# A change to a kernel

A Trainium2 kernel in Tile. Each change is traced through the code before it is run; then its result is given, and at the end why.

## The inputs

From the reference program:

~~~python
D_MODEL = 2048
BATCH = 1
SEQ = 256
DEPTH = 2
CTX_LEN = 256
GRID_W = 64
MIX_WIDTH = D_MODEL
F_GROUPS = 4
F_WIDTH = MIX_WIDTH // 4
F_GDIM = F_WIDTH // F_GROUPS
POOL_WINDOWS = (2, 4, 8, 16)
P_GROUPS = len(POOL_WINDOWS)
P_WIDTH = MIX_WIDTH // 4
P_GDIM = P_WIDTH // P_GROUPS
RET_WIDTH = MIX_WIDTH // 2
RET_HEADS = 8
RET_DK = RET_WIDTH // RET_HEADS
RET_CHUNK = 128
N_BRANCH = 3
ROPE_BASE = 10000.0
EPS = 1e-6
F_X_OFF = 0
F_G_OFF = F_X_OFF + F_WIDTH
P_X_OFF = F_G_OFF + F_WIDTH
P_G_OFF = P_X_OFF + P_WIDTH
R_Q_OFF = P_G_OFF + P_WIDTH
R_K_OFF = R_Q_OFF + RET_WIDTH
R_V_OFF = R_K_OFF + RET_WIDTH
R_G_OFF = R_V_OFF + RET_WIDTH
MG_OFF = R_G_OFF + RET_WIDTH
IN_WIDTH = MG_OFF + N_BRANCH * D_MODEL
kernel_name = "hybrid_fourier_pool_retention_dit"
_drawn_inputs = setup_inputs
def setup_inputs(seed: int = 0) -> dict:
    key = jax.random.key(seed)
    ks = jax.random.split(key, 20)
    f32 = jnp.float32
    D = D_MODEL
    def nrm(k, shape, scale):
        return jax.random.normal(k, shape, f32) * scale
    base_decay = (5.0 + jnp.arange(RET_HEADS, dtype=f32)) * math.log(2.0)
    return {
        "x": nrm(ks[0], (BATCH, SEQ, D), 1.0),
        "c": nrm(ks[1], (BATCH, D), 1.0),
        "ctx": nrm(ks[2], (BATCH, CTX_LEN, D), 1.0),
        "c_ctx": nrm(ks[3], (D,), 1.0),
        "w_ada": nrm(ks[4], (DEPTH, D, 3 * D), D ** -0.5),
        "b_ada": nrm(ks[5], (DEPTH, 3 * D), 0.01),
        "norm_g": 1.0 + nrm(ks[6], (DEPTH, D), 0.02),
        "w_in": nrm(ks[7], (DEPTH, D, IN_WIDTH), D ** -0.5),
        "w_fourier": nrm(ks[8], (DEPTH, F_GROUPS, F_GDIM, F_GDIM), F_GDIM ** -0.5),
        "w_pool": nrm(ks[9], (DEPTH, P_GROUPS, P_GDIM, P_GDIM), P_GDIM ** -0.5),
        "pool_scale": 1.0 + nrm(ks[10], (DEPTH, P_WIDTH), 0.02),
        "ret_decay_logit": base_decay[None, None, :] + nrm(ks[11], (DEPTH, 2, RET_HEADS), 0.1),
        "w_up_fourier": nrm(ks[12], (DEPTH, F_WIDTH, D), F_WIDTH ** -0.5),
        "w_up_pool": nrm(ks[13], (DEPTH, P_WIDTH, D), P_WIDTH ** -0.5),
        "w_up_ret": nrm(ks[14], (DEPTH, RET_WIDTH, D), RET_WIDTH ** -0.5),
        "w_out": nrm(ks[15], (DEPTH, D, D), D ** -0.5),
        "final_norm_g": 1.0 + nrm(ks[16], (D,), 0.02),
    }
def setup_inputs(seed=0):
    import zlib
    import numpy as np
    out = dict(_drawn_inputs(seed))
    spreads = {}
    factors = {'b_ada': 3.219, 'norm_g': 2.99, 'pool_scale': 7.593, 'final_norm_g': 2.909}
    for name, (base, spread) in spreads.items():
        noise = np.random.default_rng([zlib.crc32(name.encode()), seed]).standard_normal(out[name].shape)
        drawn = base * np.exp(spread * noise) if base else spread * noise
        out[name] = __import__('jax').numpy.asarray(drawn.astype(out[name].dtype))
    for name, factor in factors.items():
        out[name] = (out[name] * factor).astype(out[name].dtype)
    return out
~~~

## The kernel

This version passes the check below.

~~~python
import math
from collections import deque
from contextlib import ExitStack
import numpy as np
import concourse.bass as bass
import concourse.tile as tile
from concourse import mybir
from concourse._compat import with_exitstack
F32 = mybir.dt.float32
F32R = mybir.dt.float32r
BF16 = mybir.dt.bfloat16
AF = mybir.ActivationFunctionType
ALU = mybir.AluOpType
AX = mybir.AxisListType
PSUM = bass.MemoryType.PSUM
P = 128
D = 2048
KT = D // P
DEPTH = 2
NTOK = 512
SEQ = 256
HEADS = 8
DK = 128
EPS = 1e-6
QSCALE = DK ** -0.5
C_FX, C_FG, C_PX, C_PG = 0, 512, 1024, 1536
C_Q, C_K, C_V, C_RG, C_MG = 2048, 3072, 4096, 5120, 6144
V_BADA = 0
V_G = V_BADA + DEPTH * 48
V_PS = V_G + DEPTH * KT
V_C = V_PS + DEPTH * 4
V_LG = V_C + KT * 2
V_N = V_LG + DEPTH * 16
@with_exitstack
def hybrid_kernel(ctx: ExitStack, tc: tile.TileContext, a: dict, out: bass.AP):
    nc = tc.nc
    V, S, T, G = nc.vector, nc.scalar, nc.tensor, nc.gpsimd
    n_name = [0]
    def nm(s):
        n_name[0] += 1
        return f"{s}_{n_name[0]}"
    const = ctx.enter_context(tc.tile_pool(name="const", bufs=1))
    st = ctx.enter_context(tc.tile_pool(name="st", bufs=1))
    hm = ctx.enter_context(tc.tile_pool(name="hm", bufs=2 * KT))
    sm = ctx.enter_context(tc.tile_pool(name="sm", bufs=8))
    accp = ctx.enter_context(tc.tile_pool(name="accp", bufs=5, space=PSUM))
    mxp = ctx.enter_context(tc.tile_pool(name="mxp", bufs=3, space=PSUM))
    def acc():
        return accp.tile([P, 512], F32, tag="acc", name=nm("acc"))
    def mx():
        return mxp.tile([P, 512], F32, tag="mx", name=nm("mx"))
    def gen(dtype=F32):
        return gp.tile([P, 512], dtype, tag="g", name=nm("g"))
    def hmt(dtype=F32R):
        return hm.tile([P, 512], dtype, tag="hm", name=nm("hm"))
    ident = const.tile([P, P], F32, name="ident")
    vec = const.tile([P, V_N], F32, name="vec")
    nc.sync.dma_start(out=vec, in_=a["vecs"])
    nc.gpsimd.dma_start(out=ident, in_=a["c_ident"])
    cw = const.tile([P, 4], F32, name="cw")
    nc.gpsimd.dma_start(out=cw, in_=a["c_w"])
    ones = const.tile([P, P], F32, name="ones")
    V.memset(ones, 1.0)
    ones_r = const.tile([P, P], F32R, name="ones_r")
    S.activation(ones_r, ones, AF.Copy)
    epst = const.tile([P, 1], F32, name="epst")
    V.memset(epst, EPS)
    sc = const.tile([P, KT, 2], F32, name="sc")
    S.activation(sc.rearrange("p k s -> p (k s)"), vec[:, V_C:V_C + 2 * KT], AF.Silu)
    b1 = const.tile([P, DEPTH, KT], F32, name="b1")
    for l in range(DEPTH):
        o = V_BADA + 48 * l + 16
        V.tensor_scalar(b1[:, l, :], vec[:, o:o + KT], 1.0, None, op0=ALU.add)
    lg = const.tile([P, DEPTH, 2, 8], F32, name="lg")
    wst = const.tile([P, DEPTH, 2, 2, 8], F32, name="wst")
    def decay_constants():
        nlg = DEPTH * 16
        lgx = vec[:, V_LG:V_LG + nlg]
        lgf = lg.rearrange("p l d h -> p (l d h)")
        def tiny(name):
            return sm.tile([P, nlg], F32, tag="tiny", name=nm(name))
        t_abs, t_e, t_d, t_s, t_s2, t_p = (tiny("t") for _ in range(6))
        V.tensor_scalar(t_abs, lgx, -1.0, None, op0=ALU.mult)
        V.tensor_tensor(t_abs, t_abs, lgx, op=ALU.max)
        yield
        S.activation(t_e, t_abs, AF.Exp, scale=-1.0)
        yield
        V.tensor_scalar(t_d, t_e, 2.0, None, op0=ALU.add)
        V.reciprocal(t_d, t_d)
        yield
        V.tensor_tensor(t_s, t_e, t_d, op=ALU.mult)
        yield
        V.tensor_tensor(t_s2, t_s, t_s, op=ALU.mult)
        yield
        V.tensor_scalar(t_p, t_s2, 2.0 / 17.0, 2.0 / 15.0, op0=ALU.mult, op1=ALU.add)
        for c in (13, 11, 9, 7, 5, 3, 1):
            V.tensor_tensor(t_p, t_p, t_s2, op=ALU.mult)
            yield
            V.tensor_scalar(t_p, t_p, 2.0 / c, None, op0=ALU.add)
            yield
        V.tensor_tensor(t_p, t_p, t_s, op=ALU.mult)
        yield
        V.tensor_scalar(lgf, lgx, 0.0, None, op0=ALU.min)
        V.tensor_tensor(lgf, lgf, t_p, op=ALU.subtract)
        yield
        for l in range(DEPTH):
            for t in range(2):
                for d in range(2):
                    V.tensor_scalar(wst[:, l, t, d, :], lg[:, l, d, :], cw[:, 2 * t + d:2 * t + d + 1], None, op0=ALU.mult)
        wstf = wst.rearrange("p l t d h -> p (l t d h)")
        S.activation(wstf, wstf, AF.Exp)
        yield
        V.tensor_scalar(wstf, wstf, QSCALE, None, op0=ALU.mult)
    gs = [const.tile([P, KT, 2], F32, name=f"gs{l}") for l in range(DEPTH)]
    sh = [const.tile([P, KT, 2], F32, name=f"sh{l}") for l in range(DEPTH)]
    def mm3(ps, A, B, first, last):
        (ah, al), (bh, bl) = A, B
        T.matmul(ps, ah, bh, start=first, stop=False)
        T.matmul(ps, ah, bl, start=False, stop=False)
        T.matmul(ps, al, bh, start=False, stop=last)
    def wview(name, l, c0, width):
        return a[name][l].rearrange("(k p) c -> p k c", p=P)[:, :, c0:c0 + width]
    bg = deque()
    class Steps:
        def __init__(self):
            self.q, self.now, self.free = deque(), 0.0, 0.0
        def append(self, fn, gap=2.0, after=5.0):
            self.q.append((fn, gap, self.now + after))
        def passed(self, us):
            self.now += us
            while self.q and self.now >= max(self.free, self.q[0][2]):
                fn, gap, ready = self.q.popleft()
                self.free = max(self.free, ready) + gap
                fn()
        def flush(self):
            while self.q:
                self.q.popleft()[0]()
    mix = Steps()
    class Block:
        def __init__(self, wsrc, nkt, width, units, act, done, before=None, keep=None):
            self.wsrc, self.nkt, self.width, self.units, self.act, self.done = wsrc, nkt, width, units, act, done
            self.before, self.keep = before, keep
            self.ps = None
        def load(self, k0):
            if self.keep and self.keep[k0] is not None:
                return None
            raw = st.tile([P, 2, 512], F32, tag="raw", bufs=4, name=nm("raw"))
            nc.sync.dma_start(out=raw[:, :, 0:self.width], in_=self.wsrc[:, k0:k0 + 2, :])
            return raw
        def split(self, k0, raw):
            if raw is None:
                return self.keep[k0]
            if self.keep is None:
                hi = st.tile([P, 2, 512], F32R, tag="whi", bufs=3, name=nm("whi"))
                lo = st.tile([P, 2, 512], F32R, tag="wlo", bufs=3, name=nm("wlo"))
                w = self.width
                S.activation(hi[:, :, 0:w], raw[:, :, 0:w], AF.Copy)
                V.tensor_tensor(lo[:, :, 0:w], raw[:, :, 0:w], hi[:, :, 0:w].bitcast(F32), op=ALU.subtract)
                return [(hi[:, kk, :], lo[:, kk, :]) for kk in range(2)]
            parts = []
            for kk in range(2):
                hi, lo = hmt(), gen(F32R)
                S.activation(hi, raw[:, kk, :], AF.Copy)
                V.tensor_tensor(lo, raw[:, kk, :], hi.bitcast(F32), op=ALU.subtract)
                parts.append((hi, lo))
            self.keep[k0] = parts
            return parts
        def products(self, k0, w):
            last = k0 + 2 == self.nkt
            if k0 == 0:
                if self.before:
                    self.before()
                self.ps = [None] * len(self.units)
            for u, (kind, c0, t0, n) in enumerate(self.units):
                if k0 == 0:
                    self.ps[u] = acc()
                ps = self.ps[u][:, 0:n]
                for kk in range(2):
                    kt = k0 + kk
                    wh, wl = w[kk]
                    if kind == "T":
                        mm3(ps, self.act(kt, t0, P), (wh[:, c0:c0 + n], wl[:, c0:c0 + n]), kt == 0, last and kk == 1)
                    else:
                        mm3(ps, (wh[:, c0:c0 + P], wl[:, c0:c0 + P]), self.act(kt, t0, n), kt == 0, last and kk == 1)
                if last:
                    self.done(u, self.ps[u])
                mix.passed(6 * n / 2400)
    def stream(blocks):
        chunks = [(b, k0) for b in blocks for k0 in range(0, b.nkt, 2)]
        n = len(chunks)
        raws, parts = {}, {}
        def ahead(i):
            if i < n:
                raws[i] = chunks[i][0].load(chunks[i][1])
        def prepare(i):
            if i < n:
                parts[i] = chunks[i][0].split(chunks[i][1], raws.pop(i))
        for i in range(4):
            ahead(i)
        for i in range(2):
            prepare(i)
        yield
        for i in range(n):
            prepare(i + 2)
            ahead(i + 4)
            chunks[i][0].products(chunks[i][1], parts.pop(i))
            if i % 8 in (1, 3, 5, 6, 7) and bg:
                bg.popleft()()
    h = [None] * KT
    with tc.tile_pool(name="start", bufs=1) as sp:
        sc32 = sp.tile([P, KT, 32], F32, tag="sc32", name="sc32")
        V.memset(sc32, 0.0)
        V.tensor_copy(sc32[:, :, 0:2], sc)
        wada = a["w_ada"][0].rearrange("(k p) c -> p k c", p=P)
        NF = 3
        width = 512 + NF * P
        wa, w0, wsp = {}, {}, []
        def load_ada(kb):
            for i in range(2):
                for q in range(2):
                    n = 2 * kb + (i if q else 0)
                    tag, bufs = (("raw", 4) if n % 3 < 2 else ("bgraw", 2)) if i == q else (("whi", 3) if i else ("wlo", 3))
                    w = st.tile([P, 2, 512], F32, tag=tag, bufs=bufs, name=nm("wa")).rearrange("p a (b c) -> p (a b) c", c=P)
                    nc.sync.dma_start(out=w, in_=wada[:, 8 * q:8 * q + 8, i * D + kb * P:i * D + (kb + 1) * P])
                    wa[kb, i, q] = w
        def load_first(kb):
            raw = sp.tile([P, 2, width], F32, tag="w0", bufs=2, name=nm("w0"))
            nc.sync.dma_start(out=raw[:, :, 0:512], in_=wview("w_in", 0, C_V, 512)[:, kb:kb + 2, :])
            nc.sync.dma_start(out=raw[:, :, 512:], in_=wview("w_in", 0, C_RG, NF * P)[:, kb:kb + 2, :])
            w0[kb], w0[kb + 1] = raw[:, 0, :], raw[:, 1, :]
        def first_products(kb, units):
            (whi, wlo), (hh, hl) = wsp[kb], h[kb]
            first, last = kb == 0, kb == KT - 1
            for u in units:
                if u < 4:
                    ts_ = slice(u * P, (u + 1) * P)
                    mm3(v0_acc[u], (hh[:, ts_], hl[:, ts_]), (whi[:, 0:512], wlo[:, 0:512]), first, last)
                else:
                    cs_ = slice(512 + (u - 4) * P, 512 + (u - 3) * P)
                    mm3(rg_acc[u - 4], (whi[:, cs_], wlo[:, cs_]), h[kb], first, last)
        def ada(kb):
            both = mx()
            ps = both[:, 0:2 * P]
            for i in range(2):
                for kt in range(KT):
                    g4 = kt % 4
                    T.matmul(ps[32 * g4:32 * g4 + 32, i * P:(i + 1) * P], sc32[:, kt, :], wa[kb, i, kt // 8][:, kt % 8, :],
                             start=kt < 4, stop=kt >= KT - 4, tile_position=(0, 32 * g4))
            asb = sp.tile([P, 2 * P], F32, tag="asb", bufs=2, name=nm("asb"))
            V.tensor_copy(asb, ps)
            return both[:, 2 * P:], asb
        decays = decay_constants()
        load_ada(0)
        xn = []
        for t in range(4):
            src = a["ctx"] if t < 2 else a["x"]
            xt = [hmt(F32) for _ in range(4)]
            for j in range(4):
                nc.sync.dma_start(out=xt[j], in_=src[0, (t % 2) * P:(t % 2 + 1) * P, 512 * j:512 * j + 512])
            xn.append(xt)
        load_first(0)
        load_ada(1)
        xnT = sp.tile([P, KT, 512], F32, tag="xnT", name="xnT")
        def normalize(t):
            ss = sm.tile([P, 4], F32, tag="sst", name=nm("ss"))
            for j in range(4):
                junk = sp.tile([P, 512], BF16, tag="junk", bufs=2, name=nm("junk"))
                S.activation(junk, xn[t][j], AF.Square, accum_out=ss[:, j:j + 1])
            rs = sm.tile([P, 1], F32, tag="rs", name=nm("rs"))
            V.tensor_reduce(rs, ss, axis=AX.X, op=ALU.add)
            S.activation(rs, rs, AF.Sqrt, scale=1.0 / D, bias=epst)
            V.reciprocal(rs, rs)
            for j in range(4):
                V.tensor_scalar(xn[t][j], xn[t][j], rs, None, op0=ALU.mult)
        def transposed_in(t):
            for q4 in range(4):
                pt = mx() if q4 % 2 else acc()
                for i in range(4):
                    T.transpose(pt[:, i * P:(i + 1) * P], xn[t][q4][:, i * P:(i + 1) * P], ident)
                eng = V.tensor_copy if q4 == 1 else S.copy
                eng(xnT[:, 4 * q4:4 * q4 + 4, t * P:(t + 1) * P], pt.rearrange("p (k c) -> p k c", k=4))
        started = ada(0)
        for t in range(5):
            if t < 4:
                normalize(t)
            if t:
                transposed_in(t - 1)
        v0_acc = [acc() for _ in range(4)]
        rg_acc = [acc(), mx(), mx()]
        for kb in range(KT):
            if kb % 2 == 0 and kb + 2 < KT:
                load_first(kb + 2)
            if kb + 2 < KT:
                load_ada(kb + 2)
            pst, asb = started if kb == 0 else ada(kb)
            if kb:
                first_products(kb - 1, range(2))
            for i in range(2):
                T.transpose(pst[:, i * P:(i + 1) * P], asb[:, i * P:(i + 1) * P], ident)
            red = sm.tile([P, 2, 2], F32, tag="red", name=nm("red"))
            V.tensor_reduce(red, pst.rearrange("p (i g r) -> p i r g", i=2, g=4)[:, :, 0:2, :], axis=AX.X, op=ALU.add)
            V.tensor_scalar(sh[0][:, kb, :], red[:, 0, :], vec[:, V_BADA + kb:V_BADA + kb + 1], None, op0=ALU.add)
            V.tensor_scalar(gs[0][:, kb, :], red[:, 1, :], b1[:, 0, kb:kb + 1], vec[:, V_G + kb:V_G + kb + 1], op0=ALU.add, op1=ALU.mult)
            h32 = sp.tile([P, 512], F32, tag="h32", bufs=2, name=nm("h32"))
            for s in range(2):
                V.tensor_scalar(h32[:, s * SEQ:(s + 1) * SEQ], xnT[:, kb, s * SEQ:(s + 1) * SEQ],
                                gs[0][:, kb, s:s + 1], sh[0][:, kb, s:s + 1], op0=ALU.mult, op1=ALU.add)
            hh, hl = hmt(), hmt()
            S.activation(hh, h32, AF.Copy)
            V.tensor_tensor(hl, h32, hh.bitcast(F32), op=ALU.subtract)
            h[kb] = (hh, hl)
            whi = sp.tile([P, width], F32R, tag="w0h", bufs=3, name=nm("w0h"))
            wlo = sp.tile([P, width], F32R, tag="w0l", bufs=3, name=nm("w0l"))
            S.activation(whi, w0[kb], AF.Copy)
            V.tensor_tensor(wlo, w0[kb], whi.bitcast(F32), op=ALU.subtract)
            wsp.append((whi, wlo))
            if kb:
                first_products(kb - 1, range(2, 4 + NF))
            for _ in range(2):
                next(decays, None)
        first_products(KT - 1, range(4 + NF))
        for _ in decays:
            pass
    gp = ctx.enter_context(tc.tile_pool(name="gp", bufs=38))
    g = gen
    def split(src, n=512, new=gen):
        if n <= 256:
            both = new(F32R)
            hh, hl = both[:, 0:256], both[:, 256:]
        else:
            hh, hl = new(F32R), new(F32R)
        S.activation(hh[:, 0:n], src[:, 0:n], AF.Copy)
        V.tensor_tensor(hl[:, 0:n], src[:, 0:n], hh[:, 0:n].bitcast(F32), op=ALU.subtract)
        return hh, hl
    gates = {}
    def bg_chunk(l, cols, vecs, finish):
        accs, raws = {}, {}
        todo = [(ci, c0, k0) for ci, c0 in enumerate(cols) for k0 in range(0, KT, 2)]
        def load(i):
            if i < len(todo):
                _, c0, k0 = todo[i]
                raws[i] = st.tile([P, 2, 512], F32, tag="bgraw", bufs=2, name=nm("bgraw"))
                nc.gpsimd.dma_start(out=raws[i], in_=wview("w_ada", l, c0, 512)[:, k0:k0 + 2, :])
        def unit(i):
            ci, _, k0 = todo[i]
            def run():
                if i == 0:
                    load(0)
                load(i + 1)
                raw = raws.pop(i)
                for kk in range(2):
                    for v in vecs:
                        s = sc[:, k0 + kk, v:v + 1]
                        if k0 + kk == 0:
                            accs[ci, v] = st.tile([P, 512], F32, tag="bga", bufs=4, name=nm("bga"))
                            V.tensor_scalar(accs[ci, v], raw[:, kk, :], s, None, op0=ALU.mult)
                        else:
                            V.scalar_tensor_tensor(accs[ci, v], raw[:, kk, :], s, accs[ci, v], op0=ALU.mult, op1=ALU.add)
            return run
        bg.extend(unit(i) for i in range(len(todo)))
        bg.append(lambda: None)
        bg.append(lambda: mix.append(lambda: finish(accs)))
    def bg_gate(l, j, vecs):
        c0 = 2 * D + 512 * j
        def finish(accs):
            bt = g()
            nc.gpsimd.dma_start(out=bt, in_=a["b_ada"][l, c0:c0 + 512].partition_broadcast(P))
            parts = {v: split(accs[0, v]) for v in vecs}
            def total(v):
                ps = mx()
                for i, part in enumerate(parts[v]):
                    T.matmul(ps, ones_r, part, start=i == 0, stop=i == 1)
                gt = g()
                V.tensor_tensor(gt, ps, bt, op=ALU.add)
                gates[l, v, j] = gt
            for v in vecs:
                mix.append(lambda v=v: total(v))
        bg_chunk(l, [c0], vecs, finish)
    def bg_mod(l, j):
        def finish(accs):
            ps = mx()
            for i in range(2):
                for v in range(2):
                    q = 2 * i + v
                    T.matmul(ps[32 * q:32 * q + 32, :], ones[:, 0:32], accs[i, v], start=True, stop=True, tile_position=(0, 32 * q))
            sb = g()
            V.tensor_copy(sb, ps)
            def spread():
                pt = mx()
                for i in range(4):
                    T.transpose(pt[:, i * P:(i + 1) * P], sb[:, i * P:(i + 1) * P], ident)
                vw = pt.rearrange("p (k i v r) -> p k i v r", k=4, i=2, v=2)
                ks = slice(4 * j, 4 * j + 4)
                o = V_BADA + 48 * l + 4 * j
                V.tensor_tensor(sh[l][:, ks, :], vw[:, :, 0, :, 0], vec[:, o:o + 4].unsqueeze(2).to_broadcast([P, 4, 2]), op=ALU.add)
                V.tensor_tensor(gs[l][:, ks, :], vw[:, :, 1, :, 0], b1[:, l, ks].unsqueeze(2).to_broadcast([P, 4, 2]), op=ALU.add)
                og = V_G + KT * l + 4 * j
                V.tensor_tensor(gs[l][:, ks, :], gs[l][:, ks, :], vec[:, og:og + 4].unsqueeze(2).to_broadcast([P, 4, 2]), op=ALU.mult)
            mix.append(spread)
        bg_chunk(l, [512 * j, D + 512 * j], (0, 1), finish)
    xres, h1 = {}, {}
    def layer(l):
        last = l == DEPTH - 1
        tok0, ntok = (0, NTOK) if not last else (SEQ, SEQ)
        seqs = (0, 1) if not last else (1,)
        tiles = (0, 1, 2, 3) if not last else (2, 3)
        blocks = []
        def hact(kt, t0, n):
            if l == 0:
                return tuple(x[:, t0:t0 + n] for x in h[kt])
            s, o = divmod(t0, SEQ)
            return tuple(x[:, o:o + n] for x in h1[kt, s])
        def flat(tiles_):
            return lambda kt, t0, n: tuple(x[:, t0:t0 + n] for x in tiles_[kt])
        def tblock(c0, tls, done):
            blocks.append(Block(wview("w_in", l, c0, 512), KT, 512, [("T", 0, t * P, 512) for t in tls], hact, lambda u, ps: done(tls[u], ps)))
        def fblock(c0, n, done):
            blocks.append(Block(wview("w_in", l, c0, n * P), KT, n * P, [("F", i * P, tok0, ntok) for i in range(n)], hact, done))
        def start_at_block(fn):
            i = len(blocks)
            def attach():
                old = blocks[i].before
                blocks[i].before = (lambda: (old(), fn())) if old else fn
            later.append(attach)
        later = []
        def silu(ps):
            o = g()
            S.activation(o[:, 0:ntok], ps[:, 0:ntok], AF.Silu)
            return o
        def evac(ps):
            o = g()
            S.copy(o, ps)
            return o
        cst = {}
        def retention_constants():
            for n in ("rope", "dpos", "dneg", "dcr"):
                cst[n] = g()
                nc.gpsimd.dma_start(out=cst[n], in_=a["c_" + n])
        rope_r = {}
        def rope_a(src, t):
            rope4 = cst["rope"].rearrange("p (t k c) -> p t k c", t=2, k=2)
            o, r2 = src[t], g()
            pv = o.rearrange("p (h f x c) -> p h f x c", h=4, f=2, x=2)
            rv = r2.rearrange("p (h f x c) -> p h f x c", h=4, f=2, x=2)
            sv = rope4[:, t - 2, 1, :].rearrange("p (f x c) -> p f x c", f=2, x=2)
            for x in range(2):
                G.tensor_tensor(rv[:, :, :, x, :], pv[:, :, :, 1 - x, :], sv[:, :, x, :].unsqueeze(1).to_broadcast([P, 4, 2, 32]), op=ALU.mult)
            rope_r[t] = r2
        def rope_b(src, t):
            rope4 = cst["rope"].rearrange("p (t k c) -> p t k c", t=2, k=2)
            o = src[t]
            ov = o.rearrange("p (h c) -> p h c", h=4)
            V.tensor_tensor(ov, ov, rope4[:, t - 2, 0, :].unsqueeze(1).to_broadcast([P, 4, P]), op=ALU.mult)
            V.tensor_tensor(o, o, rope_r.pop(t), op=ALU.add)
        silu_r, o_r, y_r = {}, {}, {}
        def gated(hd):
            if hd in silu_r and hd in o_r:
                yt, sr = o_r.pop(hd), silu_r.pop(hd)
                def product():
                    V.tensor_tensor(yt[:, 0:ntok], yt[:, 0:ntok], sr[:, 0:ntok], op=ALU.mult)
                def parts():
                    y_r[hd] = split(yt, ntok)
                mix.append(product, gap=0.8, after=0)
                mix.append(parts, gap=0.8, after=0)
        class Half:
            def __init__(self, half):
                self.half = half
                self.v, self.k, self.q = {}, {}, {}
                self.kT, self.qT, self.st, self.dec, self.at = {}, {}, {}, {}, {}
                self.osb, self.sq = {}, {}
            def v_done(self, t, ps):
                self.v[t] = evac(ps)
            def k_done(self, t, ps):
                self.k[t] = evac(ps)
                if t == 3:
                    for t2 in (2, 3):
                        mix.append(lambda t2=t2: rope_a(self.k, t2), gap=0.8, after=2.0)
                    mix.append(lambda: self.decayed(0), gap=1.6)
                    for t2 in (2, 3):
                        mix.append(lambda t2=t2: rope_b(self.k, t2), gap=1.0)
                    mix.append(lambda: (self.state(0), self.decayed(1)), gap=1.6)
                    for hh in range(4):
                        mix.append(lambda hh=hh: self.heads_T(self.k, (0, 1, 2, 3), self.kT, hh))
                    mix.append(lambda: self.state(1))
                    if last:
                        self.queue_heads()
            def q_done(self, t, ps):
                self.q[t] = evac(ps)
                if t == 3:
                    for t2 in (2, 3):
                        mix.append(lambda t2=t2: rope_a(self.q, t2), gap=1.2, after=2.0)
                    for t2 in (2, 3):
                        mix.append(lambda t2=t2: rope_b(self.q, t2), gap=1.0)
                    for hh in range(4):
                        mix.append(lambda hh=hh: self.heads_T(self.q, tiles, self.qT, hh))
                    if not last:
                        self.queue_heads()
            def queue_heads(self):
                for hh in range(4):
                    mix.append(lambda hh=hh: self.decays_a(hh), gap=1.0)
                for hh in range(4):
                    mix.append(lambda hh=hh: self.decays_b(hh), gap=1.0)
                for hh in range(5):
                    if hh < 4:
                        mix.append(lambda hh=hh: self.scores(hh))
                    if hh:
                        mix.append(lambda hh=hh: self.attend(hh - 1))
                    if hh > 1:
                        mix.append(lambda hh=hh: self.squares(hh - 2), gap=1.0)
                mix.append(lambda: self.squares(3), gap=1.0)
                for hh in range(4):
                    mix.append(lambda hh=hh: self.norm_a(hh))
                for hh in range(4):
                    mix.append(lambda hh=hh: self.norm_b(hh))
            def heads_T(self, src, tls, dst, hd):
                n = len(tls) * P
                pt = mx()
                for i, t in enumerate(tls):
                    T.transpose(pt[:, i * P:(i + 1) * P], src[t][:, hd * P:(hd + 1) * P], ident)
                dst[hd] = g()
                S.copy(dst[hd][:, 0:n], pt[:, 0:n])
            def decayed(self, d):
                self.kd = []
                for t in range(2):
                    o = g()
                    V.tensor_tensor(o.rearrange("p (h c) -> p h c", h=4), self.k[t].rearrange("p (h c) -> p h c", h=4),
                                    wst[:, l, t, d, 4 * self.half:4 * self.half + 4].unsqueeze(2).to_broadcast([P, 4, P]), op=ALU.mult)
                    self.kd.append(o)
            def state(self, d):
                ps = mx()
                for hh in range(4):
                    c = slice(hh * P, (hh + 1) * P)
                    for t in range(2):
                        T.matmul(ps[:, c], self.kd[t][:, c], self.v[t][:, c], start=t == 0, stop=t == 1)
                self.st[d] = evac(ps)
            def decays_a(self, hh):
                hd = 4 * self.half + hh
                lf, lb = lg[:, l, 0, hd:hd + 1], lg[:, l, 1, hd:hd + 1]
                E, qd = g(), g()
                V.tensor_scalar(E, cst["dpos"], lf, None, op0=ALU.mult)
                V.scalar_tensor_tensor(E, cst["dneg"], lb, E, op0=ALU.mult, op1=ALU.add)
                S.activation(qd[:, 0:SEQ], cst["dcr"][:, 0:SEQ], AF.Exp, scale=lf)
                S.activation(qd[:, SEQ:], cst["dcr"][:, SEQ:], AF.Exp, scale=lb)
                S.activation(E, E, AF.Exp)
                self.dec[hh] = E, qd
            def decays_b(self, hh):
                E, qd = self.dec[hh]
                for jt in range(2):
                    dd = E[:, jt * 384:jt * 384 + P]
                    V.tensor_tensor(dd, dd, ident, op=ALU.add)
                q0 = SEQ - tok0
                qv = self.qT[hh][:, q0:q0 + SEQ]
                qd3 = qd.rearrange("p (d i) -> p d i", d=2)
                V.tensor_tensor(qd3, qd3, qv.unsqueeze(1).to_broadcast([P, 2, SEQ]), op=ALU.mult)
            def scores(self, hh):
                E = self.dec[hh][0]
                for s in seqs:
                    ps = mx()
                    qs = self.qT[hh][:, s * SEQ - tok0:s * SEQ - tok0 + SEQ]
                    for jt in range(2):
                        k0 = s * SEQ + jt * P
                        T.matmul(ps[:, jt * SEQ:(jt + 1) * SEQ], self.kT[hh][:, k0:k0 + P], qs, start=True, stop=True)
                    self.at[hh, s] = g()
                    V.scalar_tensor_tensor(self.at[hh, s], ps, QSCALE, E, op0=ALU.mult, op1=ALU.mult)
            def attend(self, hh):
                c = slice(hh * P, (hh + 1) * P)
                qd = self.dec.pop(hh)[1]
                po = mx()
                for s in seqs:
                    o = po[:, s * SEQ - tok0:s * SEQ - tok0 + SEQ]
                    at = self.at.pop((hh, s))
                    for jt in range(2):
                        T.matmul(o, self.v[2 * s + jt][:, c], at[:, jt * SEQ:(jt + 1) * SEQ], start=jt == 0, stop=jt == 1 and s == 0)
                    if s == 1:
                        for d in range(2):
                            T.matmul(o, self.st[d][:, c], qd[:, d * SEQ:(d + 1) * SEQ], start=False, stop=d == 1)
                osb, o2 = g(), g()
                S.copy(osb[:, 0:ntok], po[:, 0:ntok])
                self.osb[hh] = osb, o2
            def squares(self, hh):
                osb, o2 = self.osb[hh]
                G.tensor_tensor(o2[:, 0:ntok], osb[:, 0:ntok], osb[:, 0:ntok], op=ALU.mult)
                self.sq[hh] = split(o2, ntok)
            def norm_a(self, hh):
                o2 = self.osb[hh][1]
                pm = mx()
                for i, part in enumerate(self.sq.pop(hh)):
                    T.matmul(pm[:, 0:ntok], ones_r, part[:, 0:ntok], start=i == 0, stop=i == 1)
                S.activation(o2[:, 0:ntok], pm[:, 0:ntok], AF.Sqrt, scale=1.0 / DK, bias=epst)
            def norm_b(self, hh):
                osb, o2 = self.osb.pop(hh)
                V.reciprocal(o2[:, 0:ntok], o2[:, 0:ntok])
                V.tensor_tensor(osb[:, 0:ntok], osb[:, 0:ntok], o2[:, 0:ntok], op=ALU.mult)
                hd = 4 * self.half + hh
                o_r[hd] = osb
                gated(hd)
        def rg_done(hd, ps):
            silu_r[hd] = silu(ps)
            gated(hd)
        halves = [Half(0), Half(1)]
        start_at_block(retention_constants)
        for i, hf in enumerate(halves):
            if last:
                tblock(C_Q + 512 * i, tiles, hf.q_done)
                tblock(C_V + 512 * i, (0, 1, 2, 3), hf.v_done)
                tblock(C_K + 512 * i, (0, 1, 2, 3), hf.k_done)
            else:
                if i:
                    tblock(C_V + 512 * i, (0, 1, 2, 3), hf.v_done)
                tblock(C_K + 512 * i, (0, 1, 2, 3), hf.k_done)
                tblock(C_Q + 512 * i, tiles, hf.q_done)
        hd = 0 if last else len(rg_acc)
        while hd < HEADS:
            n = min(4, HEADS - hd)
            fblock(C_RG + P * hd, n, lambda i, ps, hd=hd: rg_done(hd + i, ps))
            hd += n
        merged = {}
        def branch(b, wname, nkt, y, first):
            gt = {}
            for j in range(4):
                def gate_done(i, ps, j=j):
                    o = g()
                    S.activation(o[:, 0:ntok], ps[:, 0:ntok], AF.Sigmoid)
                    gt[j, i] = o
                def up_done(i, ps, j=j):
                    o, d = gt.pop((j, i)), 4 * j + i
                    V.tensor_tensor(o[:, 0:ntok], ps[:, 0:ntok], o[:, 0:ntok], op=ALU.mult)
                    if first:
                        merged[d] = o
                    else:
                        G.tensor_tensor(merged[d][:, 0:ntok], merged[d][:, 0:ntok], o[:, 0:ntok], op=ALU.add)
                if b == 0 and j == 1:
                    start_at_block(lambda: [bg_gate(l, jj, seqs) for jj in range(4)])
                fblock(C_MG + b * D + 512 * j, 4, gate_done)
                blocks.append(Block(wview(wname, l, 512 * j, 512), nkt, 512, [("F", i * P, 0, ntok) for i in range(4)],
                                    lambda kt, t0, n: tuple(x[:, t0:t0 + n] for x in y[kt]), up_done, before=mix.flush if j == 0 else None))
        branch(2, "w_up_ret", 8, y_r, True)
        ufx, silu_f, y_f = {}, {}, {}
        ft = {}
        def fourier_constants():
            for n in ("wf", "ccsc", "cs"):
                ft[n] = g()
            nc.gpsimd.dma_start(out=ft["wf"].rearrange("p (g c) -> p g c", g=4), in_=a["w_fourier"][l].rearrange("g p c -> p g c"))
            nc.gpsimd.dma_start(out=ft["ccsc"][:, 0:2 * P], in_=a["c_ccsc"])
            nc.gpsimd.dma_start(out=ft["cs"].rearrange("p (t c) -> p t c", t=2), in_=a["c_cs"].rearrange("t p c -> p t c"))
        def fx_done(t, ps):
            ufx[t] = evac(ps)
        def channel_maps():
            wf, ccsc = ft.pop("wf"), ft.pop("ccsc")
            for i in range(2):
                ps = mx()
                T.matmul(ps, ccsc[:, i * P:(i + 1) * P], wf, start=True, stop=True)
                ft["c", i] = evac(ps)
        def positions(gi):
            ps = mx()
            for s in seqs:
                o = ps[:, s * SEQ - tok0:s * SEQ - tok0 + SEQ]
                for jt in range(2):
                    T.matmul(o, ufx[2 * s + jt][:, gi * P:(gi + 1) * P], ft["cs"][:, jt * SEQ:(jt + 1) * SEQ], start=jt == 0, stop=jt == 1)
            ft["z", gi] = g()
            S.copy(ft["z", gi][:, 0:ntok], ps[:, 0:ntok])
        def channels(gi):
            po, z = mx(), ft.pop(("z", gi))
            for s in seqs:
                o = s * SEQ - tok0
                for i, (c0, c1) in enumerate(((0, P + 1), (P + 1, SEQ))):
                    T.matmul(po[:, o + c0:o + c1], ft["c", i][:, gi * P:(gi + 1) * P], z[:, o + c0:o + c1], start=True, stop=True)
            p3 = po[:, 0:ntok].rearrange("p (s c) -> p s c", c=SEQ)
            b, y = g(), g()
            b3 = b[:, 0:len(seqs) * (P - 1)].rearrange("p (s c) -> p s c", c=P - 1)
            y3 = y[:, 0:ntok].rearrange("p (s c) -> p s c", c=SEQ)
            S.copy(b3, p3[:, :, P + 1:])
            S.copy(y3[:, :, 0:P + 1], p3[:, :, 0:P + 1])
            ft["y", gi] = y, y3, b3
        def mirrored(gi):
            y, y3, b3 = ft.pop(("y", gi))
            V.tensor_tensor(y3[:, :, P + 1:], y3[:, :, P - 1:0:-1], b3[:, :, ::-1], op=ALU.subtract)
            V.tensor_tensor(y3[:, :, 1:P], y3[:, :, 1:P], b3, op=ALU.add)
            yt = silu_f.pop(gi)
            V.tensor_tensor(yt[:, 0:ntok], y[:, 0:ntok], yt[:, 0:ntok], op=ALU.mult)
            y_f[gi] = split(yt, ntok)
        def fg_done(i, ps):
            silu_f[i] = silu(ps)
            if i == 3:
                for n in range(6):
                    if n < 4:
                        mix.append(lambda n=n: positions(n))
                    if 1 <= n < 5:
                        mix.append(lambda n=n: channels(n - 1))
                    if n > 1:
                        mix.append(lambda n=n: mirrored(n - 2), gap=1.0)
        start_at_block(fourier_constants)
        tblock(C_FX, tiles, fx_done)
        start_at_block(lambda: mix.append(channel_maps))
        fblock(C_FG, 4, fg_done)
        branch(0, "w_up_fourier", 4, y_f, False)
        upx, silu_p, y_p = {}, {}, {}
        pc = {}
        def pool_constants():
            pc["w"] = g()
            nc.gpsimd.dma_start(out=pc["w"].rearrange("p (g c) -> p g c", g=4), in_=a["w_pool"][l].rearrange("g p c -> p g c"))
        def pool_matrix(gi):
            if gi < 4:
                raw, pc[gi] = g(), g(F32R)
                nc.gpsimd.dma_start(out=raw, in_=a["c_pool"][gi])
                S.activation(pc[gi], raw, AF.Copy)
                pc["n", gi] = g()
                for s in seqs:
                    nc.gpsimd.dma_start(out=pc["n", gi][:, s * SEQ - tok0:s * SEQ - tok0 + SEQ], in_=a["c_cnt"][gi].partition_broadcast(P))
        def px_done(t, ps):
            hi, lo = g(F32R), g(F32R)
            S.activation(hi, ps, AF.Copy)
            V.tensor_tensor(lo, ps, hi.bitcast(F32), op=ALU.subtract)
            upx[t] = hi, lo
        def windows(gi):
            pool_matrix(gi + 1)
            pmat, cnt = pc.pop(gi), pc.pop(("n", gi))
            ps = mx()
            for s in seqs:
                o = ps[:, s * SEQ - tok0:s * SEQ - tok0 + SEQ]
                for jt in range(2):
                    for i, part in enumerate(upx[2 * s + jt]):
                        T.matmul(o, part[:, gi * P:(gi + 1) * P], pmat[:, jt * SEQ:(jt + 1) * SEQ], start=jt + i == 0, stop=jt + i == 2)
            V.tensor_tensor(cnt[:, 0:ntok], ps[:, 0:ntok], cnt[:, 0:ntok], op=ALU.mult)
            pc["p", gi] = cnt
        def pooled(gi):
            po = mx()
            T.matmul(po[:, 0:ntok], pc["w"][:, gi * P:(gi + 1) * P], pc.pop(("p", gi))[:, 0:ntok], start=True, stop=True)
            yt = silu_p.pop(gi)
            o = V_PS + 4 * l + gi
            V.scalar_tensor_tensor(yt[:, 0:ntok], po[:, 0:ntok], vec[:, o:o + 1], yt[:, 0:ntok], op0=ALU.mult, op1=ALU.mult)
            y_p[gi] = split(yt, ntok)
        def pg_done(i, ps):
            silu_p[i] = silu(ps)
            if i == 3:
                for n in range(5):
                    if n < 4:
                        mix.append(lambda n=n: windows(n))
                    if n:
                        mix.append(lambda n=n: pooled(n - 1))
        tblock(C_PX, tiles, px_done)
        start_at_block(lambda: (pool_constants(), pool_matrix(0)))
        fblock(C_PG, 4, pg_done)
        branch(1, "w_up_pool", 4, y_p, False)
        m, sst, rs = {}, {}, {}
        def split_merged(d):
            m[d] = split(merged.pop(d), ntok, hmt)
        def out_start():
            while bg:
                bg.popleft()()
            mix.flush()
            for d in range(KT):
                split_merged(d)
        def projected(j, t, ps):
            if l == 0:
                xin = xins.pop((j, t))
            else:
                xin = xres[t, j]
            xo = g()
            V.tensor_tensor(xo, ps, gates[l, t // 2, j], op=ALU.mult)
            V.tensor_tensor(xo, xo, xin, op=ALU.add)
            if j == 0:
                sst[t] = sm.tile([P, 4], F32, tag="sst", name=nm("sst"))
            junk = g()
            S.activation(junk, xo, AF.Square, accum_out=sst[t][:, j:j + 1])
            if j == 3:
                r = sm.tile([P, 1], F32, tag="rs", name=nm("rs"))
                V.tensor_reduce(r, sst[t], axis=AX.X, op=ALU.add)
                S.activation(r, r, AF.Sqrt, scale=1.0 / D, bias=epst)
                V.reciprocal(r, r)
                rs[t] = r
            return xo
        def project(j, tls, done, before=None, keep=None):
            blocks.append(Block(wview("w_out", l, 512 * j, 512), KT, 512, [("T", 0, t * P - tok0, 512) for t in tls],
                                flat(m), lambda u, ps: done(j, tls[u], ps), before, keep))
        if last:
            xg, fgs = {}, {}
            def final_gains():
                for j in range(4):
                    fgs[j] = g()
                    nc.gpsimd.dma_start(out=fgs[j], in_=a["final_norm_g"][512 * j:512 * j + 512].partition_broadcast(P))
            def done(j, t, ps):
                xo = projected(j, t, ps)
                V.tensor_tensor(xo, xo, fgs[j], op=ALU.mult)
                xg[t, j] = xo
                if j == 3:
                    for j in range(4):
                        if j % 2:
                            S.activation(xg[t, j], xg[t, j], AF.Copy, scale=rs[t])
                        else:
                            V.tensor_scalar(xg[t, j], xg[t, j], rs[t], None, op0=ALU.mult)
                        nc.sync.dma_start(out=out[0, (t - 2) * P:(t - 1) * P, 512 * j:512 * j + 512], in_=xg[t, j])
            project(0, tiles, done, before=lambda: (out_start(), final_gains()))
            project(1, tiles, done)
            project(2, tiles, done)
            kept = {k0: None for k0 in range(0, KT, 2)}
            project(3, (2,), done, keep=kept)
            project(3, (3,), done, keep=kept)
        else:
            xins, xn_, xT = {}, {}, {}
            def transposed(j, s, c2):
                o = g()
                pt = mx()
                for c in range(2):
                    for t in range(2):
                        cc = 2 * c2 + c
                        T.transpose(pt[:, (2 * c + t) * P:(2 * c + t + 1) * P], xn_[2 * s + t, j][:, cc * P:(cc + 1) * P], ident)
                S.copy(o, pt)
                xT[s, 2 * j + c2] = o
            def row_scale(s):
                ps = mx()
                for t in range(2):
                    rb = g()[:, 0:P]
                    V.tensor_scalar(rb, ones, rs[2 * s + t], None, op0=ALU.mult)
                    T.matmul(ps[:, t * P:(t + 1) * P], rb, ident, start=True, stop=True)
                xT[s] = g()
                S.copy(xT[s][:, 0:SEQ], ps[:, 0:SEQ])
                xts[s, 0] = scaled(s, 0)
            def scaled(s, kt):
                xt = xT[s, kt // 2][:, (kt % 2) * SEQ:(kt % 2 + 1) * SEQ]
                G.tensor_tensor(xt, xt, xT[s][:, 0:SEQ], op=ALU.mult)
                return xt
            def next_h(s, kt):
                if kt + 1 < KT:
                    xts[s, kt + 1] = scaled(s, kt + 1)
                xt = xts.pop((s, kt))
                S.activation(xt, xt, AF.Identity, scale=gs[1][:, kt, s:s + 1], bias=sh[1][:, kt, s:s + 1])
                h1[kt, s] = split(xt, SEQ, hmt)
            xts = {}
            def load_x(j, tls):
                for t in tls:
                    xins[j, t] = g()
                    src = a["ctx"] if t < 2 else a["x"]
                    nc.gpsimd.dma_start(out=xins[j, t], in_=src[0, (t % 2) * P:(t % 2 + 1) * P, 512 * j:512 * j + 512])
            def done(j, t, ps):
                xo = projected(j, t, ps)
                xn_[t, j] = xo
                if t >= 2:
                    xres[t, j] = xo
                if t % 2:
                    s = t // 2
                    for c2 in range(2):
                        mix.append(lambda c2=c2: transposed(j, s, c2))
                    if j == 3:
                        mix.append(lambda: row_scale(s))
                        for kt in range(KT):
                            mix.append(lambda kt=kt: next_h(s, kt), gap=1.2)
            for j in range(3):
                project(j, (0, 1, 2, 3), done, before=lambda j=j: ((out_start() if j == 0 else None), load_x(j, (0, 1, 2, 3))))
            project(3, (2, 3), done, before=lambda: load_x(3, (2, 3)))
            project(3, (0, 1), done, before=lambda: load_x(3, (0, 1)))
        for fn in later:
            fn()
        return blocks, halves, rg_done
    blocks0, halves0, rg_done0 = layer(0)
    blocks1, _, _ = layer(1)
    for j in range(4):
        bg_mod(1, j)
    run = stream(blocks0 + blocks1)
    next(run)
    for t in range(4):
        halves0[0].v_done(t, v0_acc[t])
    for i, ps in enumerate(rg_acc):
        rg_done0(i, ps)
    for _ in run:
        pass
def _constants():
    f = np.float32
    n = np.arange(SEQ, dtype=np.float64)
    ang = 2 * np.pi * np.outer(n, n) / SEQ
    cs = np.concatenate([np.cos(ang)[:, 0:P + 1], np.sin(ang)[:, 1:P]], 1) / math.sqrt(SEQ)
    c = np.arange(P, dtype=np.float64)
    angc = 2 * np.pi * np.outer(c, c) / P
    ccsc = np.concatenate([np.cos(angc), -np.sin(angc)], 1) / math.sqrt(P)
    pool, cnt = np.zeros((4, SEQ, SEQ)), np.zeros((4, SEQ))
    for gi, w in enumerate((2, 4, 8, 16)):
        for i in range(SEQ):
            lo, hi = max(i - w // 2, 0), min(i + w // 2, SEQ)
            pool[gi, lo:hi, i] = 1.0
            pool[gi, i, i] -= hi - lo
            cnt[gi, i] = 1.0 / (hi - lo)
    nf = DK // 4
    inv = 10000.0 ** (-np.arange(nf) / nf)
    rope = np.zeros((2, P, 2, P))
    for t in range(2):
        pos = t * P + np.arange(P)
        for half, q in enumerate((pos // 64, pos % 64)):
            an = q[:, None] * inv[None]
            for x in range(2):
                o = half * 64 + x * 32
                rope[t, :, 0, o:o + 32] = np.cos(an)
                rope[t, :, 1, o:o + 32] = np.sin(an) * (1 if x else -1)
    j = np.arange(P)[:, None, None] + P * np.arange(2)[None, :, None]
    diff = (np.arange(SEQ)[None, None, :] - j).astype(np.float64)
    dcr = np.broadcast_to(np.concatenate([n + 1, SEQ - n])[None], (P, 2 * SEQ))
    p = np.arange(P)
    w = np.stack([SEQ - 1 - p, p, SEQ - 1 - P - p, P + p], 1)
    made = {
        "c_ident": np.eye(P),
        "c_cs": cs.reshape(2, P, SEQ),
        "c_ccsc": ccsc,
        "c_pool": pool.reshape(4, 2, P, SEQ).transpose(0, 2, 1, 3).reshape(4, P, 2 * SEQ),
        "c_cnt": cnt,
        "c_rope": rope.transpose(1, 0, 2, 3).reshape(P, 4 * P),
        "c_dpos": np.maximum(diff, 0).reshape(P, 2 * SEQ),
        "c_dneg": np.maximum(-diff, 0).reshape(P, 2 * SEQ),
        "c_dcr": dcr,
        "c_w": w,
    }
    return {k: np.ascontiguousarray(v, dtype=f) for k, v in made.items()}
_DIRECT = ["x", "ctx", "w_ada", "b_ada", "w_in", "w_fourier", "w_pool", "w_up_fourier", "w_up_pool", "w_up_ret", "w_out", "final_norm_g"]
def kernel(**inputs):
    import concourse.bacc as _bacc
    from concourse.bass_utils import run_bass_kernel_spmd as _run
    i = {k: np.asarray(v) for k, v in inputs.items()}
    def cols(v):
        return [np.ascontiguousarray(r.reshape(-1, P).T) for r in v]
    vecs = np.concatenate(
        cols(i["b_ada"]) + cols(i["norm_g"]) + cols(i["pool_scale"])
        + [np.stack([i["c_ctx"].reshape(KT, P).T, i["c"][0].reshape(KT, P).T], axis=2).reshape(P, 2 * KT)]
        + [np.broadcast_to(i["ret_decay_logit"].reshape(1, -1), (P, DEPTH * 16))],
        axis=1,
    )
    arrays = {k: np.ascontiguousarray(i[k]) for k in _DIRECT}
    arrays["vecs"] = np.ascontiguousarray(vecs)
    arrays.update(_constants())
    nc = _bacc.Bacc("TRN2", target_bir_lowering=False, num_devices=1)
    feed, aps = {}, {}
    for name, v in arrays.items():
        feed[f"in_{name}_dram"] = v
        aps[name] = nc.dram_tensor(f"in_{name}_dram", v.shape, mybir.dt.from_np(v.dtype), kind="ExternalInput").ap()
    o = nc.dram_tensor("out_0_dram", (1, SEQ, D), F32, kind="ExternalOutput").ap()
    with tile.TileContext(nc) as tc:
        with tc.manual_schedule():
            hybrid_kernel(tc, aps, o)
    r = _run(nc, [feed], core_ids=[0])
    return r.results[0]["out_0_dram"]
~~~

## The check

Each version is built for the chip and then run in the instruction-level simulator with its race detector on. The run must end, and the outputs must be finite and agree with the reference within bounds. A version can fail by a data race, a semaphore race, a deadlock, NaN or inf, wrong values, a read of memory that it has not written, or a refusal by the build. The simulator fills memory that was never written with NaN and refuses most reads of bytes that still belong to an earlier tile. Tile gives a tile its slot at its first write; tiles of one tag take their slots in the order in which the code first writes them, while other ready work may be reordered; a deadlock over slots is found when the kernel is built.

## Change 1, to the kernel above

~~~diff
--- before.py
+++ after.py
@@ -321,7 +321,7 @@
         first_products(KT - 1, range(4 + NF))
         for _ in decays:
             pass
-    gp = ctx.enter_context(tc.tile_pool(name="gp", bufs=38))
+    gp = ctx.enter_context(tc.tile_pool(name="gp", bufs=36))
     g = gen
     def split(src, n=512, new=gen):
         if n <= 256:
~~~

### Trace

1. Diff, one hunk: `gp` goes from `bufs=38` to `bufs=36`. Tag `"g"` holds 128x512 tiles of 4-byte elements, 2 KiB per partition. No shape, index, engine or semaphore line changes; space shrinks by 4 KiB. The affected writers are all `g()`/`gen()` users, among them gates, `merged`, `upx`, `pc`, `silu_p`, `xres`.

2. Space and legality: a smaller pool cannot overflow SBUF, and no operand changes. Closed. What remains is whether 36 live tiles suffice everywhere.

3. Layer 0 retention, second half. In `decays_a(3)`: v 4, kT 4, qT 4, st 2, y_r 6, o_r 1, dpos/dneg/dcr 3, E/qd 8 = 32. `scores(0)` starts after the three constants end: 29+2 = 31. By `squares(3)`, four heads hold osb, o2 and two split tiles each, 16, plus about 11 others. These fit.

4. Branch 2 of layer 0, j=3: y_r 8x2 = 16, merged 12, gates in `gt` 4 = 32; a `bg_mod` `sb` makes 33. Fits.

5. When do the output gates land? Layer 0 chunks: 40 (K,Q,V,K,Q) + 16 (RG) + 48 (branch 2) = 104; FX to 112, FG to 120, branch 0 j=0 to 130. `bg_gate` is queued at chunk 130. Pops occur at `i % 8 in (1, 3, 5, 6, 7)`: 131, 133, 134, 135, 137 and on. Each gate is 8 units + 2 = 10 items: item 10 at 145, item 20 at 161, item 30 at 177. PX is 160-167, PG 168-175. Two j gates are therefore finished by the end of PG, 4 tiles in layer 0.

6. Layer 0 pool at the end of PG: merged 16, gates 4, upx 8, `pc["w"]` 1, `pc[0]` and its count 2, silu_p 4 = 35. `windows(0)` then calls `pool_matrix(1)`, adding raw, pc and n. Can lookahead save it? The tensor engine may run the window's matmuls and release `pc[0]` before the scalar copy gets a slot, so 36 is not an immediate failure. Near `windows(2)` it is at best extremely tight. Layer 1 gives a cleaner count.

7. Layer 1: `xres[t, j] = xo` for t>=2 leaves 8 tiles live until `projected`. Layer 0 has 176+40+40 = 256 chunks. In layer 1, Q/V/K twice is 48, RG 16, branch 2 48, FX/FG 16, branch 0 j=0 10 = 138. Gates are queued at 394, again 2 modulo 8, so item 20 is at 425, item 30 at 441. PX is 424-431, PG 432-439. `seqs` is (1,), so 2 gate tiles are live.

8. Live before PG's results: xres 8, merged 16, gates 2, upx 2x2 = 4, w 1, `pc[0]` 1, n 1 = 33. `silu_p` adds 4: 37. With 36 slots, the fourth Silu write has none. Does any later work release one without it? `windows(0)` matmuls read `upx` and `pc[0]` only; running them releases `pc[0]`, and the fourth Silu tile takes that slot. Now 8+16+2+4+1+4 plus the count tile, which becomes `pc["p", 0]` in place, = 36, full.

9. Next first write: `raw` in `pool_matrix(1)`. Who can release a tile? `pc["p", 0]` is read by `pooled(0)`, queued after `windows(1)`, whose matmuls need `pc[1]`, copied from that same `raw`. `upx` lasts through `windows(3)`; `silu_p[0]` through `pooled(0)`; merged and w are read later too; gates and xres are needed in `projected`, after everything. The tensor queue keeps matmuls in program order, so `pooled(0)` cannot pass `windows(1)`. Nothing releases a slot: a cycle.

10. Does the old 38 agree? The same point holds 36, raw makes 37, `pc[1]` 38; then raw is released and n takes its slot. Exactly 38 works; 37 would already stall at `pc[1]`. This agrees with the count.

11. Could it show as overwritten data instead? Slots are granted only on release, so a shortage gives waiting, not a race or stale read. The same shortage appears in layer 0, possibly earlier; the class is the same either way. The forecast is a slot deadlock found at build time, in the pool branch.

Verdict before the run: it deadlocks (chance of passing: 5 in 100).

### Result

The version deadlocked.

~~~text
DeadlockException: Deadlock detected!
Tile raw_1398_8736 (needed by I-8737, InstDMACopy from kernel.py::148) is waiting for a slot of tag 'raw' of pool 'st' (bufs=4); all of that tag's slots are held by raw_1348_8503, raw_1359_8554, raw_1373_8625, raw_1380_8672.
Tile g_1368_8605 (needed by I-8607, InstActivation from kernel.py::706) is waiting for a slot of tag 'g' of pool 'gp' (bufs=36); all of that tag's slots are held by g_1190_7455, g_1201_7490, g_1277_8045, g_1286_8078, g_1298_8176, g_1299_8177, g_1300_8186, g_1301_8187, g_1302_8196, g_1303_8197, g_1304_8206, g_1305_8207, g_1310_8222, g_1343_8481, g_1344_8489, g_1345_8497, g_1362_8566, g_1365_8594, g_1366_8595, g_1367_8604, g_755_4380, g_756_4388, g_757_4396, g_758_4404, g_812_4804, g_813_4812, g_814_4820, g_815_4828, g_865_5218, g_866_5226, g_867_5234, g_868_5242, g_926_5659, g_927_5667, g_928_5 [cut]
If the tiles on a line above must be live at the same time, raise bufs= for their tag or give some of them another tag.
  line 933, in kernel: with tile.TileContext(nc) as tc:
~~~

## Trying a fix

The `'g'` line has layer 0 in `windows(2)`: `g_1368` is `pc[3]`, which the Copy in `pool_matrix` cannot write. By the code, its 36 holders, a list cut at the end, are 16 `merged`, 4 gates, 8 `upx`, `pc["w"]`, 3 `silu_p`, `pc["p", 2]`'s tile, 2 of `y_p[0]` and `raw`. `raw` goes only after that Copy; `upx` needs `windows(3)`, which needs `pc[3]`. `bufs=36` set it off; the `raw` line follows from the blocked queue. Recounting shows likely shortages in layer 1's `decays_a` and Fourier steps, and in the gates' `finish`. A repair that keeps `bufs=36` can shorten lives or use another tag: staging moves to tag `"raw"`, where the stream leaves two of four slots, steps finish group by group, and gates start later. More slots would undo the change.

~~~diff
--- before.py
+++ after.py
@@ -366,5 +366,9 @@
             bt = g()
             nc.gpsimd.dma_start(out=bt, in_=a["b_ada"][l, c0:c0 + 512].partition_broadcast(P))
-            parts = {v: split(accs[0, v]) for v in vecs}
+            parts = {}
+            for v in vecs:
+                both = st.tile([P, 2, 512], F32R, tag="raw", bufs=4, name=nm("gsp"))
+                two = iter((both[:, 0, :], both[:, 1, :]))
+                parts[v] = split(accs[0, v], new=lambda dtype: next(two))
             def total(v):
                 ps = mx()
@@ -497,10 +501,8 @@
                         self.queue_heads()
             def queue_heads(self):
-                for hh in range(4):
-                    mix.append(lambda hh=hh: self.decays_a(hh), gap=1.0)
-                for hh in range(4):
-                    mix.append(lambda hh=hh: self.decays_b(hh), gap=1.0)
                 for hh in range(5):
                     if hh < 4:
+                        mix.append(lambda hh=hh: self.decays_a(hh), gap=1.0)
+                        mix.append(lambda hh=hh: self.decays_b(hh), gap=1.0)
                         mix.append(lambda hh=hh: self.scores(hh))
                     if hh:
@@ -630,5 +632,5 @@
                     else:
                         G.tensor_tensor(merged[d][:, 0:ntok], merged[d][:, 0:ntok], o[:, 0:ntok], op=ALU.add)
-                if b == 0 and j == 1:
+                if b == 0 and j == 3:
                     start_at_block(lambda: [bg_gate(l, jj, seqs) for jj in range(4)])
                 fblock(C_MG + b * D + 512 * j, 4, gate_done)
@@ -683,11 +685,8 @@
             silu_f[i] = silu(ps)
             if i == 3:
-                for n in range(6):
-                    if n < 4:
-                        mix.append(lambda n=n: positions(n))
-                    if 1 <= n < 5:
-                        mix.append(lambda n=n: channels(n - 1))
-                    if n > 1:
-                        mix.append(lambda n=n: mirrored(n - 2), gap=1.0)
+                for n in range(4):
+                    mix.append(lambda n=n: positions(n))
+                    mix.append(lambda n=n: channels(n))
+                    mix.append(lambda n=n: mirrored(n), gap=1.0)
         start_at_block(fourier_constants)
         tblock(C_FX, tiles, fx_done)
@@ -702,10 +701,8 @@
         def pool_matrix(gi):
             if gi < 4:
-                raw, pc[gi] = g(), g(F32R)
-                nc.gpsimd.dma_start(out=raw, in_=a["c_pool"][gi])
-                S.activation(pc[gi], raw, AF.Copy)
-                pc["n", gi] = g()
+                pc[gi] = st.tile([P, 2, 512], F32, tag="raw", bufs=4, name=nm("praw"))
+                nc.gpsimd.dma_start(out=pc[gi][:, 0, :], in_=a["c_pool"][gi])
                 for s in seqs:
-                    nc.gpsimd.dma_start(out=pc["n", gi][:, s * SEQ - tok0:s * SEQ - tok0 + SEQ], in_=a["c_cnt"][gi].partition_broadcast(P))
+                    nc.gpsimd.dma_start(out=pc[gi][:, 1, s * SEQ - tok0:s * SEQ - tok0 + SEQ], in_=a["c_cnt"][gi].partition_broadcast(P))
         def px_done(t, ps):
             hi, lo = g(F32R), g(F32R)
@@ -715,5 +712,6 @@
         def windows(gi):
             pool_matrix(gi + 1)
-            pmat, cnt = pc.pop(gi), pc.pop(("n", gi))
+            raw, pmat, cnt = pc.pop(gi), g(F32R), g()
+            S.activation(pmat, raw[:, 0, :], AF.Copy)
             ps = mx()
             for s in seqs:
@@ -722,5 +720,5 @@
                     for i, part in enumerate(upx[2 * s + jt]):
                         T.matmul(o, part[:, gi * P:(gi + 1) * P], pmat[:, jt * SEQ:(jt + 1) * SEQ], start=jt + i == 0, stop=jt + i == 2)
-            V.tensor_tensor(cnt[:, 0:ntok], ps[:, 0:ntok], cnt[:, 0:ntok], op=ALU.mult)
+            V.tensor_tensor(cnt[:, 0:ntok], ps[:, 0:ntok], raw[:, 1, 0:ntok], op=ALU.mult)
             pc["p", gi] = cnt
         def pooled(gi):
@@ -734,9 +732,7 @@
             silu_p[i] = silu(ps)
             if i == 3:
-                for n in range(5):
-                    if n < 4:
-                        mix.append(lambda n=n: windows(n))
-                    if n:
-                        mix.append(lambda n=n: pooled(n - 1))
+                for n in range(4):
+                    mix.append(lambda n=n: windows(n))
+                    mix.append(lambda n=n: pooled(n))
         tblock(C_PX, tiles, px_done)
         start_at_block(lambda: (pool_constants(), pool_matrix(0)))
~~~

In code order the pool steps now need at most 35 `g` tiles in either layer: the matrix dies before its product tile is written, and fewer gates are live. Layer 1's Fourier steps also reach 35, its retention stays near 34. The staging fills tag `"raw"` to exactly four with the two stream tiles, so no total grows. The risk is a miscounted peak elsewhere, since other stages also relied on early releases; the arithmetic itself is unchanged. Chance of passing: 77 in 100.

The patched version passed the check.

The run confirms that the patched version builds and agrees with the reference with `bufs=36`; it was not run on a chip. The patch cures the fault by shortening lives and by staging in tag `"raw"`. It gives up the early decay steps of the retention, the Fourier and pool steps' look-ahead order and the gates' earlier start. No hunk was tested alone, so it is not proven that the retention, Fourier and gate hunks were each needed. The sixteenth `merged` holder was inferred from the code, since 15 are printed.

## Why change 1 failed

Once every slot of a tag is held, Tile grants one only when an earlier tile of the tag is released, and under `tc.manual_schedule()`, which here covers every engine, an engine that waits for one holds back the later work in its queue. So a copy from one tile of the tag into another needs both live together, and the release it waits for must not depend on that copy. Before the change, `bufs=38` left two more slots, which covered this moment.

On a chip. The build stops while the instructions are being ordered, so no program exists and nothing reaches a chip.

On a chip. The build stops while the instructions are being ordered, so no program exists and nothing reaches a chip.

The trace in hindsight. The mechanism was right: the trace worked out a stall only for layer 1's `pool_matrix(1)` and left layer 0 open, while the build stopped in layer 0's `pool_matrix(3)`. Steps 6 and 9 decided it. Step 6's 35 recounts correctly (16+4+8+1+2+4), but it left "extremely tight" open instead of carrying the count on to `windows(2)`, where 36 tiles are held and `pc[3]` is the 37th. Step 11's "possibly earlier" is settled: layer 0 stalls first. The layer 1 cycle of steps 8 to 10 recounts consistently but was not run. Step 3 counted retention in layer 0 alone; layer 1, which also keeps eight `xres` tiles, needed its own count. The patched version keeps 36 slots and lowers the demand.

To carry over. When a shared pool loses slots, carry the live count through every trip of a look-ahead loop in each layer, crediting only releases that in-order engines can still reach, and include the moment when source and copy are both live.
